# A change to a kernel

A Trainium2 kernel in raw Bass. Each change is traced through the code before it is run; then its result is given, and at the end why.

## The inputs

From the reference program:

~~~python
D_MODEL = 1024
BATCH = 1
SEQ = 256
DEPTH = 1
CHUNK = 64
Q_BLOCK = 128
EPS = 1e-6
FOX_HEADS = 8
FOX_HEAD_DIM = 64
FOX_WIDTH = FOX_HEADS * FOX_HEAD_DIM
GDN_HEADS = 4
GDN_HEAD_DIM = 128
GDN_WIDTH = GDN_HEADS * GDN_HEAD_DIM
CONV_WIDTH = 4
MIX_WIDTH = FOX_WIDTH + GDN_WIDTH
IN_SPLITS = (FOX_WIDTH, FOX_WIDTH, FOX_WIDTH, FOX_HEADS,
             GDN_WIDTH, GDN_WIDTH, GDN_WIDTH,
             GDN_HEADS, GDN_HEADS, GDN_WIDTH)
IN_WIDTH = 3 * FOX_WIDTH + FOX_HEADS + 4 * GDN_WIDTH + 2 * GDN_HEADS
MEM_LEN = 256
XA_HEADS = 4
XA_HEAD_DIM = D_MODEL // XA_HEADS
N_EXPERTS = 32
TOP_K = 4
D_EXPERT = D_MODEL
SWIGLU_LIMIT = 7.0
SWIGLU_ALPHA = 1.702
kernel_name = "hybrid_fox_gdn_xattn_moe_block"
_drawn_inputs = setup_inputs
def setup_inputs(seed: int = 0) -> dict:
    key = jax.random.key(seed)
    ks = jax.random.split(key, 32)
    L, D, F, E = DEPTH, D_MODEL, D_EXPERT, N_EXPERTS
    def nrm(k, shape, scale):
        return jax.random.normal(k, shape, jnp.float32) * scale
    def gain(k, shape):
        return 1.0 + 0.02 * jax.random.normal(k, shape, jnp.float32)
    dt = jnp.exp(jax.random.uniform(ks[9], (L, GDN_HEADS), jnp.float32, math.log(1e-3), math.log(1e-1)))
    return {
        "x": nrm(ks[0], (BATCH, SEQ, D), 1.0),
        "mem": nrm(ks[1], (BATCH, MEM_LEN, D), 1.0),
        "mix_norm": gain(ks[2], (L, D)),
        "w_in": nrm(ks[3], (L, D, IN_WIDTH), D ** -0.5),
        "b_forget": 3.0 + nrm(ks[4], (L, FOX_HEADS), 1.0),
        "fox_q_gain": gain(ks[5], (L, FOX_HEAD_DIM)),
        "fox_k_gain": gain(ks[6], (L, FOX_HEAD_DIM)),
        "fox_out_gain": gain(ks[7], (L, FOX_HEADS, FOX_HEAD_DIM)),
        "gdn_conv_w": nrm(ks[8], (L, 3 * GDN_WIDTH, CONV_WIDTH), CONV_WIDTH ** -0.5),
        "gdn_a_log": jnp.log(jax.random.uniform(ks[10], (L, GDN_HEADS), jnp.float32, 1.0, 16.0)),
        "gdn_dt_bias": dt + jnp.log(-jnp.expm1(-dt)),
        "gdn_out_gain": gain(ks[11], (L, GDN_HEAD_DIM)),
        "w_out": nrm(ks[12], (L, MIX_WIDTH, D), MIX_WIDTH ** -0.5),
        "xattn_norm": gain(ks[13], (L, D)),
        "mem_norm": gain(ks[14], (L, D)),
        "w_xq": nrm(ks[15], (L, D, D), D ** -0.5),
        "w_xkv": nrm(ks[16], (L, D, 2 * D), D ** -0.5),
        "xq_gain": gain(ks[17], (L, XA_HEAD_DIM)),
        "xk_gain": gain(ks[18], (L, XA_HEAD_DIM)),
        "w_xo": nrm(ks[19], (L, D, D), D ** -0.5),
        "moe_norm": gain(ks[20], (L, D)),
        "w_router": nrm(ks[21], (L, D, E), D ** -0.5),
        "b_router": nrm(ks[22], (L, E), 0.01),
        "w_gate_up": nrm(ks[23], (L, E, D, 2 * F), D ** -0.5),
        "b_gate_up": nrm(ks[24], (L, E, 2 * F), 0.01),
        "w_down": nrm(ks[25], (L, E, F, D), F ** -0.5),
        "b_down": nrm(ks[26], (L, E, D), 0.01),
    }
def setup_inputs(seed=0):
    import zlib
    import numpy as np
    out = dict(_drawn_inputs(seed))
    spreads = {}
    factors = {'gdn_out_gain': 2.936,
     'xattn_norm': 5.588,
     'mem_norm': 4.444,
     'xq_gain': 3.614,
     'xk_gain': 8.0,
     'b_gate_up': 42.085,
     'b_down': 48.46,
     'moe_norm': 5.89,
     'b_router': 8.0}
    for name, (base, spread) in spreads.items():
        noise = np.random.default_rng([zlib.crc32(name.encode()), seed]).standard_normal(out[name].shape)
        drawn = base * np.exp(spread * noise) if base else spread * noise
        out[name] = __import__('jax').numpy.asarray(drawn.astype(out[name].dtype))
    for name, factor in factors.items():
        out[name] = (out[name] * factor).astype(out[name].dtype)
    return out
~~~

## The kernel

This version passes the check below. Parts that the changes do not touch are left out, as marked.

~~~python
from contextlib import ExitStack
import concourse.bass as bass
from concourse import mybir
F32 = mybir.dt.float32
I32 = mybir.dt.int32
ALU = mybir.AluOpType
ACT = mybir.ActivationFunctionType
AX = mybir.AxisListType
P = 128
T = 256
TB = T // P
D = 1024
KD = D // P
EPS = 1e-6
FH, FD = 8, 64
GH, GD = 4, 128
CONV = 4
CHUNK = 64
XH, XD = 4, 256
NE, TOPK = 32, 4
# ... lines 21 to 30 left out
WIDE = 512
# ... lines 32 to 35 left out
PRE_FILLS = 17
JOB_FILLS = 12
def layer_kernel(nc, x, mem, mix_norm, w_in, b_forget, fox_q_gain, fox_k_gain, fox_out_gain,
# ... lines 39 to 42 left out
    with ctx:
        def sb(name, shape, dt=F32):
            return ctx.enter_context(nc.sbuf_tensor(name, shape, dt))
        def sem(name):
            return ctx.enter_context(nc.semaphore(name))
        ring = sb("ring", [P, OWN * SLOT])
        xs = sb("xs", [P, TB, D])
        hn = sb("hn", [P, TB, D])
        hT = sb("hT", [P, KD, T])
        mixT = sb("mixT", [P, KD, T])
        kvx = sb("kvx", [P, 4096])
        early = sb("early", [P, 4096])
        work = sb("work", [P, 7936])
        ident = sb("ident", [P, P])
        prefix = sb("prefix", [P, P])
        ones = sb("ones", [P, P])
        cprefix = sb("cprefix", [P, P])
        cones = sb("cones", [P, P])
# ... lines 61 to 66 left out
        fqk_gain = sb("fqk_gain", [P, 2])
        fout_gain = sb("fout_gain", [P, 4])
        gout_gain = sb("gout_gain", [P, 1])
        conv_w = sb("conv_w", [P, 12, CONV])
        gate_b = sb("gate_b", [P, 12])
        alog = sb("alog", [P, GH])
        brt = sb("brt", [P, NE])
        x_gain = sb("x_gain", [P, 2, 2])
        wsm = sb("wsm", [P, KD, 16])
        wr = sb("wr", [P, KD, NE])
        ss = sb("ss", [P, 8])
        rs = sb("rs", [P, 8])
# ... lines 79 to 90 left out
        frs = sb("frs", [P, TB, FH])
        grs = sb("grs", [P, TB, GH])
        xmx = sb("xmx", [P, XH, 2])
        xsum = sb("xsum", [P, XH, 2])
# ... lines 95 to 104 left out
        eps = sb("eps", [P, 1])
        flag = sb("flag", [P, 1], I32)
        ps = [ctx.enter_context(nc.psum_tensor(f"ps{i}", [P, WIDE], F32)) for i in range(8)]
        def cut(buf, base, *shape):
            n = 1
            for s in shape:
                n *= s
            v = buf[:, base:base + n]
            if len(shape) == 2:
                v = v.rearrange("p (a b) -> p a b", a=shape[0])
            if len(shape) == 3:
                v = v.rearrange("p (a b c) -> p a b c", a=shape[0], b=shape[1])
            return v
        kxT = cut(kvx, 0, KD, T)
        vx = cut(kvx, 2048, TB, D)
        mn = cut(early, 0, TB, D)
        mT = cut(early, 2048, KD, T)
        kbn = cut(early, 0, TB, GH, P)
        vb = cut(early, 1024, TB, GH, P)
        fqT = cut(work, 0, 4, T)
        fqz = mixT[:, :, :]
        fkT = cut(work, 1024, 4, T)
# ... lines 127 to 132 left out
        rn = cut(work, 7424, 2, T)
        G0 = PRE * SLOT
        raw = cut(ring, G0, 12, T + CONV - 1 + 1)
        cv = cut(ring, G0 + 3120, 12, T)
# ... lines 137 to 141 left out
        dec = cut(ring, G0 + 8240, TB, GH, P)
        AT = cut(ring, G0 + 9264, TB, GH, P)
        qkT = cut(ring, G0 + 10288, TB, GH, P)
        assert 11312 <= (OWN - PRE) * SLOT
        ATl = [cut(work, 0, TB, GH, P), cut(work, 1024, TB, GH, P)]
# ... lines 147 to 152 left out
        Sd = cut(ring, G0 + 512, GH, P)
# ... lines 154 to 161 stand in the diff
        uS = cut(work, 3072, 2, WIDE)
# ... lines 163 to 173 left out
        free = [sem(f"free{i}") for i in range(8)]
        s_mem, s_x = sem("mem_loaded"), [sem(f"x_loaded{tb}") for tb in range(TB)]
        s_par, s_par2 = sem("params_loaded"), sem("gate_weights_loaded")
        s_bgu = sem("expert_bias_loaded")
        s_const = sem("constants_built")
# ... lines 179 to 182 left out
        s_raw, s_sq, s_nrm = sem("projection_copied"), sem("squared"), sem("head_normed")
# ... lines 184 to 188 left out
        s_conv, s_silu = sem("conv_done"), sem("silu_done")
        s_garg, s_dec, s_kop, s_AT = (sem(n) for n in (
            "decay_argument", "decays_done", "gdn_operands", "gdn_matrices"))
# ... lines 192 to 194 left out
        s_xm, s_xe, s_xp, s_xpt, s_xo = (sem(n) for n in (
            "xattn_max", "xattn_exp", "xattn_probs", "xattn_probs_turned", "xattn_out"))
# ... lines 197 to 201 left out
        j_g, j_u, j_sg, j_a, j_T, j_aT = (sem(n) for n in (
            "job_gate", "job_up", "job_sigmoid", "job_act", "job_act_turn", "job_act_turned"))
        j_D, j_y, j_sc, j_add, j_ga, j_ct = (sem(n) for n in (
            "job_down", "job_rows_out", "job_scattered", "job_added", "job_gather", "job_weights_turn"))
        j_t = sem("job_product")
# ... lines 207 to 213 stand in the diff
        def plan(name, bank):
            turn[name] = (bank, uses[bank])
            uses[bank] += 1
        rot = [0]
        def plan_next(*names):
            for n in names:
                plan(n, rot[0] % 8)
                rot[0] += 1
        plan_next(*[f"xT{i}" for i in range(4)])
# ... lines 223 to 229 stand in the diff
                    plan(f"fcum{h // 2}", 6 + h // 2 % 2)
# ... lines 231 to 233 left out
        plan("fo0", 4)
# ... lines 235 to 248 stand in the diff
                        plan(f"Y{n}_{tb}", 2 + tb)
# ... lines 250 to 262 left out
        rot[0] = 0
# ... lines 264 to 278 stand in the diff
        plan_next("lg0", "lg1")
# ... lines 280 to 285 left out
        def into(pe, name):
            bank, before = turn[name]
            if before:
                pe.wait_ge(free[bank], before)
            return ps[bank]
        def filled(ins, name):
            ins.then_inc(full[turn[name][0]], 1)
        def bank_of(eng, name):
            bank, before = turn[name]
            eng.wait_ge(full[bank], before + 1)
            return ps[bank]
        def read(ins, name):
            ins.then_inc(free[turn[name][0]], 1)
# ... lines 299 to 319 left out
        def pre_w(pe, f):
            pe.wait_ge(landed[f % PRE], 16 * (f // PRE + 1))
            return slot(f % PRE).rearrange("p (k n) -> p k n", k=KD)
        def full_of(name):
            return full[turn[name][0]], turn[name][1] + 1
        def free_of(name):
            return free[turn[name][0]], turn[name][1] + 1
# ... lines 327 to 340 left out
        def _(sp):
            def pre_fill(f):
                if f >= PRE:
                    sp.wait_ge(*full_of(last_bank[f - PRE]))
                sp.dma_start(slot(f % PRE).rearrange("p (k n) -> p k n", k=KD), pre_fills[f]).then_inc(landed[f % PRE], 16)
# ... lines 346 to 363 left out
            def store(jobs):
                for n in range(2):
# ... lines 366 to 375 stand in the diff
                expert_fill(0, 0, m, 0, fresh=True)
            for f in range(PRE_FILLS - 3, PRE_FILLS):
                pre_fill(f)
            for m, name in ((6, "vx3"), (2, "qx3"), (7, f"xO{XH - 1}"), (0, "xo1"), (1, "xo3")):
                sp.wait_ge(*full_of(name))
# ... lines 381 to 403 left out
        def _(pool):
# ... lines 405 to 439 left out
            for n in range(len(LEVELS)):
                if n == 2:
                    pool.wait_ge(s_T0, 2)
                for tb in range(TB):
                    if n == 0:
                        pool.wait_ge(s_fo, TB)
                        pool.wait_ge(*free_of(f"kk{tb}"))
                        pool.wait_ge(*free_of(f"fT{tb}"))
                    if n >= 2:
                        pool.wait_ge(*full_of(f"X{n - 2}_{tb}"))
                    pool.tensor_tensor(ATl[n % 2][:, tb, :, :], AT[:, tb, :, :],
# ... lines 451 to 485 stand in the diff
                    for s, v in arrived[tb]:
                        act.wait_ge(s, v)
                    c = slice(cols + tb, cols + tb + 1)
# ... lines 489 to 506 stand in the diff
                        s, v = sq_read[i]
                        act.wait_ge(s, v)
                    act.wait_ge(s_raw, raws + i + 1)
                    ins = act.activation(sq[:, 2 * (i % 2):2 * (i % 2) + 2, :], b, ACT.Square)
                    read(ins, f"{name}{i}")
            act.wait_ge(s_gv, 2)
            act.wait_ge(*free_of("gate0"))
            act.wait_ge(*free_of("gate1"))
            link(act.activation(gabs[:, :, :], gv[:, :, 0:12], ACT.Abs))
            link(act.activation(gabs[:, :, :], gabs[:, :, :], ACT.Exp, scale=-1.0))
            act.activation(gln[:, :, :], gabs[:, :, :], ACT.Ln, bias=1.0).then_inc(s_gln, 1)
# ... lines 518 to 527 stand in the diff
                b = bank_of(act, f"fv{i}")
                read(act.activation(fv[:, i, :], b[:, :], ACT.Copy), f"fv{i}")
            for h in range(FH + 1):
                if h < FH:
# ... lines 532 to 534 left out
                    act.activation(fP[:, h % 2, 0:P], fS[:, h % 2, 0:P], ACT.Exp, bias=fmx[:, h, 0:1],
                                   accum_out=fsum[:, h, 0:1]).then_inc(s_fp, 1)
                    act.activation(fP[:, h % 2, P:3 * P], fS[:, h % 2, P:3 * P], ACT.Exp, bias=fmx[:, h, 1:2],
                                   accum_out=fsum[:, h, 1:2]).then_inc(s_fp, 1)
                if h >= 1:
# ... lines 540 to 542 left out
                    ins = act.activation(fPT[:, (h - 1) % 2, :], b[:, 0:3 * P], ACT.Copy)
# ... lines 544 to 550 stand in the diff
            for tb in range(TB):
                act.wait_ge(s_garg, 2 + tb)
# ... lines 553 to 581 stand in the diff
                    if n >= 2:
                        act.wait_ge(*full_of(f"YT{n - 1}_{tb}"))
# ... lines 584 to 592 left out
            for tb in range(TB):
# ... lines 594 to 627 stand in the diff
                act.activation(rt[:, tb, 3, :], lg[:, tb, :], ACT.Exp, bias=rcol[:, tb, 3:4]).then_inc(s_re, 1)
# ... lines 629 to 657 left out
        def _(dve):
            V = nc.vector
            steps = [0]
            def link(ins):
                steps[0] += 1
                ins.then_inc(s_dv, 1)
                dve.wait_ge(s_dv, steps[0])
            rooted = [0]
            def root_wait():
                rooted[0] += 1
                dve.wait_ge(s_root, rooted[0])
            def norm_rows(src, dst, cols, blocks=range(TB)):
# ... lines 670 to 676 stand in the diff
                    q, tb = i % 2, i // 2
# ... lines 678 to 685 left out
            dve.wait_ge(s_par, 16 * 14)
            for tb in range(TB):
                b = bank_of(dve, f"gate{tb}")
# ... lines 689 to 697 stand in the diff
                    ins = V.scalar_tensor_tensor(d, d, gain[c], r, ALU.mult, ALU.mult)
                    if c == tiles - 1:
                        ins.then_inc(s_nrm, 1)
                        dve.wait_ge(s_nrm, root)
# ... lines 702 to 711 left out
            V.reciprocal(beta[:, :, :], beta[:, :, :]).then_inc(s_nlf, 1)
# ... lines 713 to 720 stand in the diff
                    ins = V.scalar_tensor_tensor(d, fqT[r, 2 * i:2 * i + 2, :], fqk_gain[r, 0:1], rn[r, :, :],
                                                 ALU.mult, ALU.mult)
                    if half:
                        ins.then_inc(s_nrm, 1)
                        dve.wait_ge(s_nrm, i + 1)
# ... lines 726 to 757 left out
            for tb in range(TB):
# ... lines 759 to 761 left out
                dve.wait_ge(free[turn[f"fo{tb}"][0]], turn[f"fo{tb}"][1] + 1)
                if tb == 0:
                    dve.wait_ge(*full_of("fks1"))
# ... lines 765 to 771 stand in the diff
                read(V.tensor_copy(gcum[:, tb, :, :], b[:, 0:2 * GH].rearrange("p (a h) -> p a h", a=2)), f"GS{tb}")
                dve.wait_ge(free[turn[f"GS{tb}"][0]], turn[f"GS{tb}"][1] + 1)
            V.tensor_tensor(sc4[:, :, 2, :], gcum[:, :, 1, :], gcum[:, :, 0, :], ALU.subtract).then_inc(s_garg, 1)
            for tb in range(TB):
                b = bank_of(dve, f"GB{tb}")
                for h in range(GH):
                    ins = V.scalar_tensor_tensor(dec[:, tb, h, :], b[:, P * h:P * h + P], gcum[:, tb, 0, h:h + 1],
                                                 dmask[:, :], ALU.subtract, ALU.add)
                    if h < GH - 1:
                        link(ins)
# ... lines 782 to 787 stand in the diff
                for c in range(1, CONV):
                    ins = V.scalar_tensor_tensor(cv[:, i, :], raw[:, i, c:c + T], conv_w[:, i, c:c + 1], cv[:, i, :],
                                                 ALU.mult, ALU.add)
                    if c < CONV - 1:
# ... lines 792 to 801 stand in the diff
# ... lines 802 to 804 left out
            for tb in range(TB):
                dve.wait_ge(*free_of(f"bB{tb}"))
# ... lines 807 to 817 left out
            for tb in range(TB):
                b = bank_of(dve, f"qk{tb}")[:, :].rearrange("p (h c) -> p h c", h=GH)
                read(V.tensor_tensor(qkT[:, tb, :, :], b, dec[:, tb, :, :], ALU.mult), f"qk{tb}")
# ... lines 821 to 827 stand in the diff
                dve.wait_ge(s_lvl, tb + 1)
# ... lines 829 to 834 stand in the diff
                        b = bank_of(dve, f"Y{n}_{tb}")[:, :].rearrange("p (h c) -> p h c", h=GH)
                        dve.wait_ge(*free_of(f"X0_{tb}" if n == 1 else f"Y{n - 1}_{tb}"))
# ... lines 837 to 843 left out
            for c in range(4):
# ... lines 845 to 847 left out
                if c < 3:
                    b = bank_of(dve, f"S{c}")[:, :].rearrange("p (h d) -> p h d", h=GH)
                    if c:
# ... lines 851 to 853 left out
                        dve.wait_ge(*(full_of(f"go{tb}") if c % 2 else (s_os, c // 2 + 1)))
# ... lines 855 to 857 left out
            for tb in range(TB):
# ... lines 859 to 865 stand in the diff
                dve.wait_ge(free[turn[f"go{tb}"][0]], turn[f"go{tb}"][1] + 1)
# ... lines 867 to 871 left out
            def residual(name, banks=range(4)):
                for i in banks:
                    b = bank_of(dve, f"{name}{i}")
                    n0 = WIDE * (i // 2)
                    dst = xs[:, i % 2, n0:n0 + WIDE]
                    read(V.tensor_tensor(dst, dst, b[:, :], ALU.add), f"{name}{i}")
                for i in banks:
                    dve.wait_ge(*free_of(f"{name}{i}"))
            residual("wo")
            norm_rows(xs, hn, 0)
# ... lines 882 to 899 stand in the diff
# ... lines 900 to 1008 left out
        def _(pe):
            M = nc.tensor
            def turn_rows(src, name, ready, banks=range(4)):
                for i in banks:
# ... lines 1013 to 1015 left out
                    for k in range(4):
# ... lines 1017 to 1024 stand in the diff
                            ins = M.matmul(b[:, T * c:T * c + T], w[:, k, P * (2 * i + c):P * (2 * i + c) + P], rhsT[:, k, :],
                                           start=(k == 0), stop=(k == KD - 1))
                    filled(ins, f"{name}{i0 + i}")
# ... lines 1028 to 1032 left out
            def evacuated(name):
                pe.wait_ge(*free_of(name))
# ... lines 1035 to 1044 left out
            def sumsq(name, src, i, width):
                b = into(pe, f"{name}{i}")
                q = sq[:, 2 * (i % 2):2 * (i % 2) + 2, :].rearrange("p a t -> p (a t)")
                if width == 1:
                    M.matmul(b[:, 0:T], ones[:, :], q[:, 0:T], start=True, stop=False)
                    ins = M.matmul(b[:, 0:T], ones[:, :], q[:, T:2 * T], start=False, stop=True)
                else:
                    ins = M.matmul(b[:, :], src[:, :], q, start=True, stop=True)
# ... lines 1053 to 1069 stand in the diff
            w = pre_w(pe, 2)
# ... lines 1071 to 1113 left out
            for name, src, rhs in (("GB", gg, cprefix), ("bB", beta, ident)):
                for tb in range(TB):
                    b = into(pe, f"{name}{tb}")
                    for h in range(GH):
# ... lines 1118 to 1128 stand in the diff
            for tb in range(TB):
# ... lines 1130 to 1147 left out
            for tb in range(TB):
                for name, src in (("ktok", gk), ("vtok", gvT)):
                    b = into(pe, f"{name}{tb}")
                    for h in range(GH):
# ... lines 1152 to 1167 stand in the diff
                    if n == 1:
# ... lines 1169 to 1261 left out
                values_part(1, tb, 0, KD)
# ... lines 1263 to 1303 stand in the diff
            token_bank(w, mixT, "xo0", 0)
# ... lines 1305 to 1470 left out
~~~

## The check

Each version is built for the chip and then run in the instruction-level simulator with its race detector on. The run must end, and the outputs must be finite and agree with the reference within bounds. A version can fail by a data race, a semaphore race, a deadlock, NaN or inf, wrong values, a read of memory that it has not written, or a refusal by the build. The simulator fills memory that was never written with NaN and refuses most reads of bytes that still belong to an earlier tile.

## Change 1, to the kernel above

~~~diff
--- before.py
+++ after.py
@@ -154,8 +154,8 @@
         go = cut(ring, G0 + 1024, TB, GH * GD)
         gsq = cut(ring, G0 + 2048, 1, GH * GD)
         qxT = cut(work, 0, KD, T)
-        xP = cut(work, 2048, 2, 2 * T)
-        xPT = cut(work, 3072, 2, 2 * T)
+        xP = cut(work, 2048, XH, 2 * T)
+        xPT = cut(work, 4096, 2, 2 * T)
         hgT = cut(work, 0, KD, P)
         actT = cut(work, 1024, KF, P)
         gS = cut(work, 2048, 2, WIDE)
@@ -207,7 +207,7 @@
         s_pv, s_os, s_T0, s_bdn = (sem(n) for n in (
             "fox_values_used", "gdn_state_read", "inverse_start", "down_bias_loaded"))
         s_ident, s_gain = sem("identity_built"), sem("norm_gains_loaded")
-        s_arg, s_root = sem("root_argument"), sem("root_taken")
+        s_arg, s_ln, s_root = sem("root_argument"), sem("logarithm_taken"), sem("inverse_root_taken")
         s_out = sem("stored")
         turn = {}
         uses = [0] * 8
@@ -223,7 +223,7 @@
         plan_next("gate0", "gate1")
         plan_next("fq0", "fq1")
         plan_next(*[f"mT{i}" for i in range(4)])
-        plan_next("fk0", "fk1", "cumT0", "cumT1", "fqs0", "fqs1", "fks0", "fks1", "fv0", "fv1")
+        plan_next("fqs0", "fqs1", "fk0", "fk1", "cumT0", "cumT1", "fks0", "fks1", "fv0", "fv1")
         for h in range(FH + 2):
             if h < FH:
                 if h % 2 == 0:
@@ -235,14 +235,15 @@
         plan("fo1", 5)
         rot[0] = 0
         plan_next("GS0", "GS1", "GB0", "GB1", "bB0", "bB1")
-        plan_next(*[f"gr{i}" for i in range(6)])
-        plan_next(*[f"gs{i}" for i in range(4)])
+        plan_next(*[f"gr{i}" for i in range(5)])
+        plan_next("gs0", "gs1", "gr5", "gs2", "gs3")
         plan_next("z0", "z1", "fT0", "fT1", "kx0", "kx1")
         plan_next("kk0", "kk1", "ktok0", "vtok0", "ktok1", "vtok1", "qk0", "qk1")
-        plan_next("kx2", "kx3", "kxs0", "kxs1", "kxs2", "kxs3")
+        plan_next("kxs0", "kxs1", "X0_0", "X0_1", "kx2", "kx3", "kxs2", "kxs3")
         for n in range(len(LEVELS)):
-            plan(f"X{n}_0", 0)
-            plan(f"X{n}_1", 1)
+            if n:
+                plan(f"X{n}_0", 0)
+                plan(f"X{n}_1", 1)
             if n > 0:
                 for tb in range(TB):
                     if n < len(LEVELS) - 1:
@@ -264,15 +265,11 @@
         plan_next(*[f"wo{i}" for i in range(4)])
         plan_next("vx2", "vx3")
         plan_next(*[f"h2T{i}" for i in range(4)])
-        plan_next(*[f"qx{i}" for i in range(4)])
-        plan_next(*[f"qxs{i}" for i in range(4)])
-        for h in range(XH + 2):
-            if h < XH:
-                plan(f"xS{h}", h % 2)
-            if 1 <= h <= XH:
-                plan(f"xPT{h - 1}", 2 + (h - 1) % 2)
-            if 2 <= h:
-                plan(f"xO{h - 2}", 4 + (h - 2) % 2)
+        plan_next("qx0", "qx1", "qx2", "qxs0", "qxs1", "qx3", "qxs2", "qxs3")
+        for h in range(XH):
+            plan(f"xS{h}", (0, 1, 6, 7)[h])
+            plan(f"xPT{h}", 2 + h % 2)
+            plan(f"xO{h}", 4 + h % 2)
         rot[0] = 0
         plan_next(*[f"xo{i}" for i in range(4)])
         plan_next(*[f"h3T{i}" for i in range(4)])
@@ -366,10 +363,28 @@
                     sp.wait_ge(j_add, 4 * jobs - 2 + 2 * n)
                     c = slice(WIDE * n, WIDE * n + WIDE)
                     sp.dma_start(out_v[:, :, c], xs[:, :, c]).then_inc(s_out, 16)
-            for f in range(PRE_FILLS - 3):
-                if f == 0:
-                    for tb in range(TB):
-                        sp.wait_ge(s_x[tb], 16)
+            def load(dst, src, s=s_par):
+                sp.dma_start(dst, src, allow_slow_non_contiguous=True).then_inc(s, 16)
+            for tb in range(TB):
+                load(xs[:, tb, :], x[0, P * tb:P * tb + P, :], s_x[tb])
+            for tb in range(TB):
+                sp.wait_ge(s_x[tb], 16)
+            pre_fill(0)
+            load(mn, mem[0].rearrange("(t p) d -> p t d", p=P), s_mem)
+            for i, g in enumerate((fox_q_gain, fox_k_gain)):
+                load(fqk_gain[0:FD, i:i + 1], g[0].rearrange("(p o) -> p o", o=1))
+                load(fqk_gain[FD:P, i:i + 1], g[0].rearrange("(p o) -> p o", o=1))
+            load(fout_gain[:, :], fox_out_gain[0].rearrange("(j a) d -> (a d) j", a=2))
+            load(gout_gain[:, :], gdn_out_gain[0].rearrange("(p o) -> p o", o=1))
+            load(conv_w[:, :, :], gdn_conv_w[0].rearrange("(j p) k -> p j k", p=P))
+            load(gate_b[:, 0:FH], b_forget[0:1, :].to_broadcast([P, FH]))
+            load(gate_b[:, FH:12], gdn_dt_bias[0:1, :].to_broadcast([P, GH]))
+            load(alog[:, :], gdn_a_log[0:1, :].to_broadcast([P, GH]))
+            load(brt[:, :], b_router[0:1, :].to_broadcast([P, NE]))
+            for i, g in enumerate((xq_gain, xk_gain)):
+                load(x_gain[:, i, :], g[0].rearrange("(j p) -> p j", p=P))
+            load(wr[:, :, :], w_router[0].rearrange("(p k) n -> p k n", k=KD))
+            for f in range(1, PRE_FILLS - 3):
                 pre_fill(f)
             sp.wait_ge(*free_of("gT1"))
             for m in range(PRE, OWN):
@@ -451,35 +466,28 @@
                                        lmask[:, n:n + 1, :].to_broadcast([P, GH, P]), ALU.mult).then_inc(s_lvl, 1)
         @block.scalar
         def _(act):
-            def load(dst, src, s=s_par):
+            def load(dst, src, s):
                 act.dma_start(dst, src, allow_slow_non_contiguous=True).then_inc(s, 16)
-            for tb in range(TB):
-                load(xs[:, tb, :], x[0, P * tb:P * tb + P, :], s_x[tb])
             for i, g in enumerate((mix_norm, mem_norm, xattn_norm, moe_norm)):
                 load(gains[:, i, :], g[0].rearrange("(p k) -> p k", k=KD), s_gain)
             load(wsm[:, :, 0:8], w_in_v[:, :, FF:FF + 8], s_par2)
             load(wsm[:, :, 8:16], w_in_v[:, :, GA:GA + 8], s_par2)
-            load(mn, mem[0].rearrange("(t p) d -> p t d", p=P), s_mem)
-            for i, g in enumerate((fox_q_gain, fox_k_gain)):
-                load(fqk_gain[0:FD, i:i + 1], g[0].rearrange("(p o) -> p o", o=1))
-                load(fqk_gain[FD:P, i:i + 1], g[0].rearrange("(p o) -> p o", o=1))
-            load(fout_gain[:, :], fox_out_gain[0].rearrange("(j a) d -> (a d) j", a=2))
-            load(gout_gain[:, :], gdn_out_gain[0].rearrange("(p o) -> p o", o=1))
-            load(conv_w[:, :, :], gdn_conv_w[0].rearrange("(j p) k -> p j k", p=P))
-            load(gate_b[:, 0:FH], b_forget[0:1, :].to_broadcast([P, FH]))
-            load(gate_b[:, FH:12], gdn_dt_bias[0:1, :].to_broadcast([P, GH]))
-            load(alog[:, :], gdn_a_log[0:1, :].to_broadcast([P, GH]))
-            load(brt[:, :], b_router[0:1, :].to_broadcast([P, NE]))
-            for i, g in enumerate((xq_gain, xk_gain)):
-                load(x_gain[:, i, :], g[0].rearrange("(j p) -> p j", p=P))
-            load(wr[:, :, :], w_router[0].rearrange("(p k) n -> p k n", k=KD))
             steps = [0]
             def link(ins):
                 steps[0] += 1
                 ins.then_inc(s_ac, 1)
                 act.wait_ge(s_ac, steps[0])
-            def root(dst, src, n):
-                return act.activation(dst, src, ACT.Sqrt, scale=1.0 / n, bias=eps[:, 0:1])
+            powers = [0]
+            def inverse_root(dst, src, n, name=None):
+                ins = act.activation(dst, src, ACT.Ln, scale=1.0 / n, bias=eps[:, 0:1])
+                if name:
+                    read(ins, name)
+                    act.wait_ge(*free_of(name))
+                else:
+                    ins.then_inc(s_ln, 1)
+                    powers[0] += 1
+                    act.wait_ge(s_ln, powers[0])
+                act.activation(dst, dst, ACT.Exp, scale=-0.5).then_inc(s_root, 1)
             squares = [0]
             def root_mean_squares(src, junk, cols, arrived):
                 for tb in range(TB):
@@ -489,18 +497,19 @@
                     act.activation(junk[:, tb, :], src[:, tb, :], ACT.Square, accum_out=ss[:, c]).then_inc(s_ss, 1)
                     squares[0] += 1
                     act.wait_ge(s_ss, squares[0])
-                    root(rs[:, c], ss[:, c], D).then_inc(s_root, 1)
+                    inverse_root(rs[:, c], ss[:, c], D)
             def head_roots(name, i, n, before, tiles=2):
                 b = bank_of(act, f"{name}{i}")
-                if before:
+                if before > 0:
                     act.wait_ge(s_nrm, before)
-                read(root(rn[:, 0:tiles, :], b[:, 0:tiles * T].rearrange("p (a t) -> p a t", a=tiles), n), f"{name}{i}")
+                r = rn[:, :, :] if tiles == 2 else rn[:, i % 2:i % 2 + 1, :]
+                inverse_root(r, b[:, 0:tiles * T].rearrange("p (a t) -> p a t", a=tiles), n, f"{name}{i}")
             act.wait_ge(s_ident, 1)
             junk = cut(kvx, 0, TB, D)
             root_mean_squares(xs, junk, 2, [[(s_x[tb], 16)] for tb in range(TB)])
             root_mean_squares(mn, junk, 0, [[(s_mem, 16)], []])
-            def project(name, dst, n, sq_read, raws):
-                for i in range(n):
+            def project(name, dst, banks, sq_read, raws):
+                for i in banks:
                     b = bank_of(act, f"{name}{i}")[:, :].rearrange("p (a t) -> p a t", a=2)
                     act.activation(dst[:, 2 * i:2 * i + 2, :], b, ACT.Copy).then_inc(s_raw, 1)
                     if sq_read[i] is not None:
@@ -518,10 +527,10 @@
             act.activation(beta[:, :, :], gv[:, :, 12:16], ACT.Exp, scale=-1.0).then_inc(s_gln, 1)
             act.wait_ge(s_par, 16 * 14)
             act.activation(ea[:, :], alog[:, :], ACT.Exp).then_inc(s_gln, 1)
-            project("fq", fqT, 2, [None, None], 0)
-            project("fk", fkT, 2, [full_of("fqs0"), full_of("fqs1")], 2)
+            project("fq", fqT, range(2), [None, None], 0)
             for i in range(2):
                 head_roots("fqs", i, FD, i)
+            project("fk", fkT, range(2), [full_of("fqs0"), full_of("fqs1")], 2)
             for i in range(2):
                 head_roots("fks", i, FD, 2 + i)
             for i in range(2):
@@ -544,7 +553,7 @@
                     read(ins, f"fPT{h - 1}")
             for tb in range(TB):
                 act.wait_ge(s_arg, tb + 1)
-                root(frs[:, tb, :], frs[:, tb, :], FD).then_inc(s_root, 1)
+                inverse_root(frs[:, tb, :], frs[:, tb, :], FD)
             act.wait_ge(s_garg, 1)
             act.activation(sc4[:, :, 0, :], gcum[:, :, 0, :], ACT.Exp).then_inc(s_dec, 1)
             act.activation(sc4[:, :, 2, :], sc4[:, :, 2, :], ACT.Exp).then_inc(s_dec, 1)
@@ -553,29 +562,35 @@
                 b = bank_of(act, f"GB{tb}")
                 read(act.activation(expG[:, tb, :, :], b[:, :].rearrange("p (h c) -> p h c", h=GH), ACT.Exp), f"GB{tb}")
                 act.activation(dec[:, tb, :, :], dec[:, tb, :, :], ACT.Exp).then_inc(s_dec, 1)
-            for i in range(6):
+            def raw_in(i):
                 b = bank_of(act, f"gr{i}")[:, :].rearrange("p (a t) -> p a t", a=2)
                 read(act.activation(raw[:, 2 * i:2 * i + 2, CONV - 1:CONV - 1 + T], b, ACT.Copy), f"gr{i}")
-            for i in range(2):
+            def silu(i):
                 act.wait_ge(s_conv, 4 * i + 4)
                 act.activation(cv[:, 4 * i:4 * i + 4, :], cv[:, 4 * i:4 * i + 4, :], ACT.Silu).then_inc(s_silu, 1)
             for i in range(4):
-                act.wait_ge(s_silu, i // 2 + 1)
+                raw_in(i)
+            for i in range(4):
+                if i % 2 == 0:
+                    silu(i // 2)
+                    act.wait_ge(s_silu, i // 2 + 1)
                 if i == 0:
                     act.wait_ge(s_fo, TB)
                 if i >= 2:
                     act.wait_ge(*full_of(f"gs{i - 2}"))
                 act.activation(sq[:, 2 * (i % 2):2 * (i % 2) + 2, :], cv[:, 2 * i:2 * i + 2, :], ACT.Square).then_inc(s_sq, 1)
-            act.wait_ge(s_conv, 12)
-            act.activation(cv[:, 8:12, :], cv[:, 8:12, :], ACT.Silu).then_inc(s_silu, 1)
+                if i % 2:
+                    raw_in(4 + i // 2)
             for i in range(4):
                 head_roots("gs", i, 1.0, 4 + i)
+            silu(2)
             for i in range(2):
                 b = bank_of(act, f"z{i}")
                 read(act.activation(zs[:, i, :], b[:, :], ACT.Silu), f"z{i}")
-            project("kx", kxT, 4, [full_of("gs2"), full_of("gs3"), full_of("kxs0"), full_of("kxs1")], 4)
-            for i in range(4):
-                head_roots("kxs", i, XD, 8 + i, tiles=1)
+            for i0 in (0, 2):
+                project("kx", kxT, range(i0, i0 + 2), [full_of("gs2"), full_of("gs3"), full_of("kxs0"), full_of("kxs1")], 4)
+                for i in (i0, i0 + 1):
+                    head_roots("kxs", i, XD, 8 + i - 1, tiles=1)
             for n in range(1, len(LEVELS)):
                 for tb in range(TB):
                     b = bank_of(act, f"X{n}_{tb}")
@@ -594,34 +609,44 @@
                 b = bank_of(act, f"go{tb}")
                 act.activation(gsq[:, 0, :], b[:, :], ACT.Square).then_inc(s_gsq, 1)
                 act.wait_ge(s_gsq, 2 * tb + 2)
-                root(grs[:, tb, :], grs[:, tb, :], GD).then_inc(s_root, 1)
+                inverse_root(grs[:, tb, :], grs[:, tb, :], GD)
             root_mean_squares(xs, cut(work, 0, TB, D), 0, [[free_of(f"wo{tb}"), free_of(f"wo{2 + tb}")] for tb in range(TB)])
             memory_values(2)
             memory_values(3)
-            project("qx", qxT, 4, [full_of("kxs2"), full_of("kxs3"), full_of("qxs0"), full_of("qxs1")], 8)
+            qx_read = [full_of("kxs2"), full_of("kxs3"), full_of("qxs0"), full_of("qxs1")]
+            project("qx", qxT, range(2), qx_read, 8)
             for i in range(4):
-                head_roots("qxs", i, XD, 12 + i, tiles=1)
-            for h in range(XH + 2):
-                if h < XH:
-                    act.wait_ge(s_xm, h + 1)
-                    b = bank_of(act, f"xS{h}")[:, :].rearrange("p (a t) -> p a t", a=2)
-                    if h >= 2:
-                        act.wait_ge(*full_of(f"xPT{h - 2}"))
-                    for qb in range(2):
-                        ins = act.activation(xP[:, h % 2, T * qb:T * qb + T], b[:, qb, :], ACT.Exp, scale=XD ** -0.5,
-                                             bias=xmx[:, h, qb:qb + 1], accum_out=xsum[:, h, qb:qb + 1])
-                        if qb:
-                            read(ins, f"xS{h}")
-                        else:
-                            ins.then_inc(s_xe, 1)
-                if 1 <= h <= XH:
-                    b = bank_of(act, f"xPT{h - 1}")
-                    if h >= 3:
-                        act.wait_ge(*full_of(f"xO{h - 3}"))
-                    read(act.activation(xPT[:, (h - 1) % 2, :], b[:, :], ACT.Copy), f"xPT{h - 1}")
+                if i < 2:
+                    head_roots("qxs", i, XD, 12 + i - 1, tiles=1)
+                    project("qx", qxT, [2 + i], qx_read, 8)
+            for i in range(2, 4):
+                head_roots("qxs", i, XD, 12 + i - 1, tiles=1)
+            def exps(h):
+                act.wait_ge(s_xm, h + 1)
+                b = bank_of(act, f"xS{h}")[:, :].rearrange("p (a t) -> p a t", a=2)
+                for qb in range(2):
+                    ins = act.activation(xP[:, h, T * qb:T * qb + T], b[:, qb, :], ACT.Exp, scale=XD ** -0.5,
+                                         bias=xmx[:, h, qb:qb + 1], accum_out=xsum[:, h, qb:qb + 1])
+                    if qb:
+                        read(ins, f"xS{h}")
+                    else:
+                        ins.then_inc(s_xe, 1)
+            def turned_probs(h):
+                b = bank_of(act, f"xPT{h}")
                 if h >= 2:
-                    b = bank_of(act, f"xO{h - 2}")[:, :].rearrange("p (a t) -> p a t", a=2)
-                    read(act.activation(mixT[:, 2 * (h - 2):2 * (h - 2) + 2, :], b, ACT.Copy), f"xO{h - 2}")
+                    act.wait_ge(*full_of(f"xO{h - 2}"))
+                read(act.activation(xPT[:, h % 2, :], b[:, :], ACT.Copy), f"xPT{h}")
+            def outputs(h):
+                b = bank_of(act, f"xO{h}")[:, :].rearrange("p (a t) -> p a t", a=2)
+                read(act.activation(mixT[:, 2 * h:2 * h + 2, :], b, ACT.Copy), f"xO{h}")
+            for step, h in (("S", 0), ("S", 1), ("S", 2), ("T", 0), ("S", 3), ("T", 1), ("O", 0), ("T", 2), ("O", 1),
+                            ("T", 3), ("O", 2), ("O", 3)):
+                if step == "S":
+                    exps(h)
+                elif step == "T":
+                    turned_probs(h)
+                else:
+                    outputs(h)
             root_mean_squares(xs, cut(work, 2048, TB, D), 4, [[free_of(f"xo{tb}"), free_of(f"xo{2 + tb}")] for tb in range(TB)])
             for tb in range(TB):
                 act.wait_ge(s_lg, tb + 1)
@@ -670,7 +695,6 @@
                 for tb in blocks:
                     root_wait()
                     r = rs[:, cols + tb:cols + tb + 1]
-                    link(V.reciprocal(r, r))
                     V.tensor_scalar(dst[:, tb, :], src[:, tb, :], r, None, ALU.mult).then_inc(s_hn, 1)
             def turned(name, dst, gain, banks=range(4)):
                 for i in banks:
@@ -689,9 +713,8 @@
                 V.tensor_tensor(gv[:, tb, 0:12], b[:, 0:12], gate_b[:, :], ALU.add).then_inc(s_gv, 1)
                 read(V.tensor_copy(gv[:, tb, 12:16], b[:, 12:16]), f"gate{tb}")
             def head_norm(name, i, dst, gain, tiles, root):
-                dve.wait_ge(*free_of(f"{name}{i}"))
-                r = rn[:, 0:2 // tiles, :]
-                link(V.reciprocal(r, r))
+                root_wait()
+                r = rn[:, :, :] if tiles == 1 else rn[:, i % 2:i % 2 + 1, :]
                 for c in range(tiles):
                     n = 2 // tiles
                     d = dst[:, 2 * i + c:2 * i + c + n, :]
@@ -713,8 +736,7 @@
             dve.wait_ge(s_nlf, 2)
             turned("mT", mT, 1)
             for i in range(2):
-                dve.wait_ge(*free_of(f"fqs{i}"))
-                link(V.reciprocal(rn[:, :, :], rn[:, :, :]))
+                root_wait()
                 for half in range(2):
                     r = slice(FD * half, FD * half + FD)
                     d = fqz.rearrange("p (t a) n -> p t a n", a=2)[r, 2 * i:2 * i + 2, half, :]
@@ -765,7 +787,6 @@
                 link(V.tensor_tensor(fsq.rearrange("p (h d) -> p h d", h=FH), o, o, ALU.mult))
                 V.tensor_reduce(frs[:, tb, :], fsq.rearrange("p (h d) -> p h d", h=FH), AX.X, ALU.add).then_inc(s_arg, 1)
                 root_wait()
-                link(V.reciprocal(frs[:, tb, :], frs[:, tb, :]))
                 V.tensor_tensor(o, o, frs[:, tb, :].unsqueeze(2).to_broadcast([P, FH, FD]), ALU.mult).then_inc(s_fo, 1)
             for tb in range(TB):
                 b = bank_of(dve, f"GS{tb}")
@@ -782,6 +803,11 @@
                     else:
                         ins.then_inc(s_garg, 1)
             for i in range(12):
+                if i == 4:
+                    for tb in range(TB):
+                        dve.wait_ge(s_dec, 3 + tb)
+                        b = bank_of(dve, f"bB{tb}")[:, :].rearrange("p (h c) -> p h c", h=GH)
+                        read(V.tensor_tensor(AT[:, tb, :, :], b, dec[:, tb, :, :], ALU.mult), f"bB{tb}")
                 if i % 2 == 0:
                     dve.wait_ge(free[turn[f"gr{i // 2}"][0]], turn[f"gr{i // 2}"][1] + 1)
                 link(V.tensor_scalar(cv[:, i, :], raw[:, i, 0:T], conv_w[:, i, 0:1], None, ALU.mult))
@@ -792,10 +818,6 @@
                         link(ins)
                     else:
                         ins.then_inc(s_conv, 1)
-            for tb in range(TB):
-                dve.wait_ge(s_dec, 3 + tb)
-                b = bank_of(dve, f"bB{tb}")[:, :].rearrange("p (h c) -> p h c", h=GH)
-                read(V.tensor_tensor(AT[:, tb, :, :], b, dec[:, tb, :, :], ALU.mult), f"bB{tb}")
             for i in range(4):
                 head_norm("gs", i, cv, [GD ** -0.5 if i < 2 else 1.0], 1, 5 + i)
             for tb in range(TB):
@@ -821,7 +843,7 @@
             for tb in range(TB):
                 V.tensor_tensor(qd[:, :, P * tb:P * tb + P], gq[:, :, P * tb:P * tb + P], expG[:, tb, :, :],
                                 ALU.mult).then_inc(s_kop, 1)
-            for i in range(4):
+            def key_norms(i):
                 head_norm("kxs", i, kxT, [x_gain[:, 1, c:c + 1] for c in range(2)], 2, 9 + i)
             idb = ident[:, :].unsqueeze(1).to_broadcast([P, GH, P])
             for tb in range(TB):
@@ -829,6 +851,8 @@
                 V.tensor_tensor(TiT[:, tb, :, :], idb, ATl[0][:, tb, :, :], ALU.subtract).then_inc(s_T0, 1)
                 b = bank_of(dve, f"X0_{tb}")[:, :].rearrange("p (h c) -> p h c", h=GH)
                 read(V.tensor_tensor(Ti[:, tb, :, :], idb, b, ALU.subtract), f"X0_{tb}")
+            for i in range(4):
+                key_norms(i)
             for n in range(1, len(LEVELS)):
                 for tb in range(TB):
                     if n < len(LEVELS) - 1:
@@ -859,7 +883,6 @@
                 dve.wait_ge(s_gsq, 2 * tb + 1)
                 V.tensor_reduce(grs[:, tb, :], gsq[:, 0, :].rearrange("p (h d) -> p h d", h=GH), AX.X, ALU.add).then_inc(s_gsq, 1)
                 root_wait()
-                link(V.reciprocal(grs[:, tb, :], grs[:, tb, :]))
                 b = bank_of(dve, f"go{tb}")[:, :].rearrange("p (h d) -> p h d", h=GH)
                 g = go[:, tb, :].rearrange("p (h d) -> p h d", h=GH)
                 read(V.tensor_tensor(g, b, grs[:, tb, :].unsqueeze(2).to_broadcast([P, GH, GD]), ALU.mult), f"go{tb}")
@@ -882,18 +905,24 @@
             turned("h2T", hT, 2)
             for i in range(4):
                 head_norm("qxs", i, qxT, [x_gain[:, 0, c:c + 1] for c in range(2)], 2, 13 + i)
-            for h in range(XH + 1):
-                if h < XH:
-                    b = bank_of(dve, f"xS{h}")[:, :].rearrange("p (a t) -> p a t", a=2)
-                    link(V.tensor_reduce(xmx[:, h, :], b, AX.X, ALU.max))
-                    V.tensor_scalar(xmx[:, h, :], xmx[:, h, :], -(XD ** -0.5), None, ALU.mult).then_inc(s_xm, 1)
-                if h:
-                    g = h - 1
-                    dve.wait_ge(s_xe, g + 1)
-                    dve.wait_ge(free[turn[f"xS{g}"][0]], turn[f"xS{g}"][1] + 1)
-                    link(V.reciprocal(xsum[:, g, :], xsum[:, g, :]))
-                    pv = xP[:, g % 2, :].rearrange("p (a t) -> p a t", a=2)
-                    V.tensor_tensor(pv, pv, xsum[:, g, :].unsqueeze(2).to_broadcast([P, 2, T]), ALU.mult).then_inc(s_xp, 1)
+            def row_max(h):
+                b = bank_of(dve, f"xS{h}")[:, :].rearrange("p (a t) -> p a t", a=2)
+                link(V.tensor_reduce(xmx[:, h, :], b, AX.X, ALU.max))
+                V.tensor_scalar(xmx[:, h, :], xmx[:, h, :], -(XD ** -0.5), None, ALU.mult).then_inc(s_xm, 1)
+            def over_sums(h):
+                dve.wait_ge(s_xe, h + 1)
+                dve.wait_ge(*free_of(f"xS{h}"))
+                link(V.reciprocal(xsum[:, h, :], xsum[:, h, :]))
+                pv = xP[:, h, :].rearrange("p (a t) -> p a t", a=2)
+                V.tensor_tensor(pv, pv, xsum[:, h, :].unsqueeze(2).to_broadcast([P, 2, T]), ALU.mult).then_inc(s_xp, 1)
+            row_max(0)
+            row_max(1)
+            over_sums(0)
+            row_max(2)
+            over_sums(1)
+            row_max(3)
+            over_sums(2)
+            over_sums(3)
             residual("xo", range(3))
             norm_rows(xs, hn, 4, [0])
             turned("h3T", hT, 3, range(2))
@@ -1017,8 +1046,8 @@
                         ins = M.transpose(b[:, P * k:P * k + P],
                                           src[:, tb, :].rearrange("p (d k) -> p k d", k=KD)[:, 4 * q + k, :], ident[:, :])
                     filled(ins, f"{name}{i}")
-            def channel_banks(w, rhsT, name, i0=0):
-                for i in range(2):
+            def channel_banks(w, rhsT, name, i0=0, banks=range(2)):
+                for i in banks:
                     b = into(pe, f"{name}{i0 + i}")
                     for c in range(2):
                         for k in range(KD):
@@ -1053,17 +1082,17 @@
                 filled(ins, f"{name}{i}")
             channel_banks(pre_w(pe, 0), hT, "fq")
             turn_rows(mn, "mT", 3)
+            pe.wait_ge(s_const, 1)
+            for i in range(2):
+                evacuated(f"fq{i}")
+                sumsq("fqs", cones, i, 2)
             channel_banks(pre_w(pe, 1), hT, "fk")
-            pe.wait_ge(s_const, 1)
             pe.wait_ge(s_nlf, 2)
             b = into(pe, "cumT0")
             filled(M.matmul(b[:, 0:FH], prefix[:, :], nlf[:, 0, :], start=True, stop=True), "cumT0")
             b = into(pe, "cumT1")
             M.matmul(b[:, 0:FH], ones[:, :], nlf[:, 0, :], start=True, stop=False)
             filled(M.matmul(b[:, 0:FH], prefix[:, :], nlf[:, 1, :], start=False, stop=True), "cumT1")
-            for i in range(2):
-                evacuated(f"fq{i}")
-                sumsq("fqs", cones, i, 2)
             for i in range(2):
                 evacuated(f"fk{i}")
                 sumsq("fks", cones, i, 2)
@@ -1118,11 +1147,14 @@
                         ins = M.matmul(b[:, P * h:P * h + P], src[:, tb, h:h + 1].to_broadcast([P, P]), rhs[:, :],
                                        start=True, stop=True)
                     filled(ins, f"{name}{tb}")
-            for c in range(3):
+            for c in range(2):
                 channel_banks(pre_w(pe, 3 + c), hT, "gr", 2 * c)
-            for i in range(4):
-                pe.wait_ge(s_sq, i + 1)
-                sumsq("gs", ones, i, 2)
+            w = pre_w(pe, 5)
+            for half in range(2):
+                channel_banks(w, hT, "gr", 4, [half])
+                for i in (2 * half, 2 * half + 1):
+                    pe.wait_ge(s_sq, i + 1)
+                    sumsq("gs", ones, i, 2)
             w = pre_w(pe, 6)
             for tb in range(TB):
                 token_bank(w, hT, f"z{tb}", tb)
@@ -1152,16 +1184,19 @@
                         ins = M.transpose(b[:, P * h:P * h + P], src[:, h, P * tb:P * tb + P], ident[:, :])
                     filled(ins, f"{name}{tb}")
             key_products("qk", gq)
-            channel_banks(pre_w(pe, 8), mT, "kx", 2)
-            for i in range(4):
+            for i in range(2):
                 evacuated(f"kx{i}")
                 sumsq("kxs", ones, i, 1)
             for tb in range(TB):
                 pe.wait_ge(s_lvl, tb + 1)
                 b = into(pe, f"X0_{tb}")
                 for h in range(GH):
-                    ins = M.matmul(b[:, P * h:P * h + P], ATl[0][:, tb, h, :], ident[:, :], start=True, stop=True)
+                    ins = M.transpose(b[:, P * h:P * h + P], ATl[0][:, tb, h, :], ident[:, :])
                 filled(ins, f"X0_{tb}")
+            channel_banks(pre_w(pe, 8), mT, "kx", 2)
+            for i in range(2, 4):
+                evacuated(f"kx{i}")
+                sumsq("kxs", ones, i, 1)
             for n in range(1, len(LEVELS)):
                 for tb in range(TB):
                     pe.wait_ge(s_lvl, 2 * n + tb + 1)
@@ -1263,41 +1298,51 @@
             turn_rows(hn, "h2T", 5)
             for i in range(4):
                 evacuated(f"h2T{i}")
-            for c in range(2):
-                channel_banks(pre_w(pe, 13 + c), hT, "qx", 2 * c)
-                for i in (2 * c, 2 * c + 1):
+            channel_banks(pre_w(pe, 13), hT, "qx")
+            w = pre_w(pe, 14)
+            for half in range(2):
+                channel_banks(w, hT, "qx", 2, [half])
+                for i in (0, 1) if half == 0 else (2, 3):
                     evacuated(f"qx{i}")
                     sumsq("qxs", ones, i, 1)
-            pe.wait_ge(s_nrm, 16)
-            for h in range(XH + 2):
-                if h < XH:
-                    b = into(pe, f"xS{h}")
+            def scores(h):
+                pe.wait_ge(s_nrm, 13 + h)
+                b = into(pe, f"xS{h}")
+                for qb in range(2):
+                    for c in range(2):
+                        ins = M.matmul(b[:, T * qb:T * qb + T], qxT[:, 2 * h + c, P * qb:P * qb + P], kxT[:, 2 * h + c, :],
+                                       start=(c == 0), stop=(c == 1))
+                filled(ins, f"xS{h}")
+            def turn_probs(h):
+                pe.wait_ge(s_xp, h + 1)
+                b = into(pe, f"xPT{h}")
+                for mb in range(2):
                     for qb in range(2):
-                        for c in range(2):
-                            ins = M.matmul(b[:, T * qb:T * qb + T], qxT[:, 2 * h + c, P * qb:P * qb + P], kxT[:, 2 * h + c, :],
-                                           start=(c == 0), stop=(c == 1))
-                    filled(ins, f"xS{h}")
-                if 1 <= h <= XH:
-                    g = h - 1
-                    pe.wait_ge(s_xp, h)
-                    b = into(pe, f"xPT{g}")
+                        ins = M.transpose(b[:, T * mb + P * qb:T * mb + P * qb + P],
+                                          xP[:, h, T * qb + P * mb:T * qb + P * mb + P], ident[:, :])
+                filled(ins, f"xPT{h}")
+            def weighted_values(h):
+                evacuated(f"xPT{h}")
+                b = into(pe, f"xO{h}")
+                for c in range(2):
                     for mb in range(2):
-                        for qb in range(2):
-                            ins = M.transpose(b[:, T * mb + P * qb:T * mb + P * qb + P],
-                                              xP[:, g % 2, T * qb + P * mb:T * qb + P * mb + P], ident[:, :])
-                    filled(ins, f"xPT{g}")
-                if h >= 2:
-                    g = h - 2
-                    if g == 0:
-                        evacuated("vx2")
-                        evacuated("vx3")
-                    evacuated(f"xPT{g}")
-                    b = into(pe, f"xO{g}")
-                    for c in range(2):
-                        for mb in range(2):
-                            ins = M.matmul(b[:, T * c:T * c + T], vx[:, mb, XD * g + P * c:XD * g + P * c + P],
-                                           xPT[:, g % 2, T * mb:T * mb + T], start=(mb == 0), stop=(mb == 1))
-                    filled(ins, f"xO{g}")
+                        ins = M.matmul(b[:, T * c:T * c + T], vx[:, mb, XD * h + P * c:XD * h + P * c + P],
+                                       xPT[:, h % 2, T * mb:T * mb + T], start=(mb == 0), stop=(mb == 1))
+                filled(ins, f"xO{h}")
+            evacuated("vx2")
+            evacuated("vx3")
+            scores(0)
+            scores(1)
+            scores(2)
+            turn_probs(0)
+            scores(3)
+            turn_probs(1)
+            weighted_values(0)
+            turn_probs(2)
+            weighted_values(1)
+            turn_probs(3)
+            weighted_values(2)
+            weighted_values(3)
             for g in range(XH):
                 evacuated(f"xO{g}")
             w = pre_w(pe, 15)
~~~

### Trace

1. Hunks in order.
   - Views: `xP` grows to four slots, work 2048..4096. `xPT` moves to work 4096..5120.
   - Semaphores: `s_ln` is added.
   - Bank plan: fqs moves before fk, gr5 between gs1 and gs2, kxs0/kxs1/X0 before kx2/kx3. The qx group is reordered, and xS uses banks 0, 1, 6, 7.
   - SP: takes the x, mem and `s_par` loads from ACT.
   - ACT: `root` becomes `inverse_root` (Ln, then Exp with scale -0.5). rn is used by halves for kxs and qxs. raw/silu/square, kx, qx and cross attention are reordered.
   - DVE: reciprocals go, and `root_wait` replaces the free waits. The bB product moves into the convolution loop, key norms move after X0, and attention becomes helpers.
   - PE: matching reorders. X0 uses `transpose`. `s_nrm` 16 becomes 13+h.

2. Parameter count. SP issues on `s_par` 4 (fqk) + fout + gout + conv + 2 gate_b + alog + brt + 2 x_gain + wr = 14, and `wait_ge(s_par, 16 * 14)` needs all of them. x and mem keep `s_x` and `s_mem`. SP blocks only on its own `s_x` before `pre_fill(0)`, so nothing cyclic starts there. The three printed ACT loads all pass `s`.

3. `inverse_root`. Exp's read of what Ln wrote on the same engine needs a wait or an explicit drain here, since the Trainium skill's VectorE page reports a ScalarE accumulator output read stale with no semaphore between. Unnamed path: Ln increments `s_ln`, `powers` becomes 1, 2, ..., and ACT waits before Exp. Named path: Ln increments the bank's free semaphore, and ACT waits for that exact value. Exp of -0.5·ln(mean+eps) is the reciprocal root, so dropping DVE's reciprocal gives the same value. The argument is positive because eps is added.

4. Do `s_root` numbers match on both sides? ACT: rows 2, mem 2, fqs 2, fks 2, frs 2, gs 4, kxs 4, grs 2, rows 2, qxs 4, rows. DVE follows the same sequence: norm_rows, fqs, (fks, hidden lines), frs, gs, kxs, grs, norm_rows, qxs. X0 sits between gs and kxs and takes no root. frs comes before gs on both. The numbering agrees as far as printed.

5. rn reuse. Norm counts are fqs 1-2, fks 3-4, gs 5-8, kxs 9-12, qxs 13-16.
   - kxs0 waits `8 + 0 - 1` = 7 and overwrites rn half 0, yet gs3 (norm 8) reads both halves. Is that a race?
   - ACT first needs `bank_of(kxs0)`. kxs0 is in bank 6 after kk0, and PE issues it after `key_products("qk", gq)`, ktok and kk. kk and ktok consume gk, which is cv 4..7 and includes gs3's result, so a wait for norm 8 must precede them; that wait is in lines left out. The printed qk multiply on DVE also follows the gs norms, though it frees banks 4 and 5, not 6.
   - The order therefore runs gs3 norm, PE, kxs0 full, ACT.
   - kxs1 waits 8, kxs2 waits 9 (reader of half 0), kxs3 waits 10. qxs0 waits 11, which is kxs2, the last user of half 0. qxs1 waits 12, qxs2 13, qxs3 14. Both sides index `i % 2`; the 1-tile ACT shape [P,1,256] equals DVE's `n`=1.

6. Front order. Banks: mT 0-3, fqs 4,5 after gate, fk 6,7 after fq, cumT 0,1, fks 2,3, fv 4,5. PE issues fq, mT, fqs, fk, cumT, fks in that order. ACT runs fq, fqs0, then waits norm 1 for fqs1. DVE reaches fqs after mT, which PE has already issued. fk's squares wait for full fqs0/fqs1. No cycle forms.

7. Convolution stage. Banks: GS 0,1; GB 2,3; bB 4,5; gr0..gr4 = 6,7,0,1,2; gs0 3, gs1 4, gr5 5, gs2 6, gs3 7; z 0,1; fT 2,3; kx0,1 4,5; kk 6,7; ktok0, vtok0, ktok1, vtok1 0-3; qk 4,5.
   - gs1 needs bB0 freed. DVE frees it at i=4, needing `s_dec` 3 and 4, which ACT posts before `raw_in(0)`.
   - First trip: ACT copies gr0..gr3, silu(0) at `s_conv` 4, squares 0 and 1, then raw_in(4). PE has issued gr4 before waiting `s_sq` 1.
   - Middle: silu(1) needs conv 8, from gr2 and gr3. Square 2 waits gs0; square 3 waits gs1; raw_in(5) needs gr5, which PE issues after gs1.
   - Last: gs2 and gs3 use `s_sq` 3 and 4. Roots follow, and DVE's norms follow conv 12 from gr5. silu(2) then finds `s_conv` 12 met. It closes without a loop.

8. Key stage. kxs0,1 banks 6,7; X0 banks 0,1; kx2,3 banks 2,3; kxs2,3 banks 4,5. qk0 waits for kx0 in bank 4, freed by ACT's square before ACT waits for kxs0. X0 waits `s_lvl`, from the pool and not from key norms. DVE reads X0, then runs key_norms(0), which gives norm 9 that kxs2 waits for. PE has kx2 after X0. kx2's square waits full kxs0. Level 1 reuses banks 0 and 1 through `into`. `M.transpose` of the ATl block gives the same in.T as the matmul with identity, fp32 to fp32 PSUM.

9. Query stage. Banks: wo 0-3, vx2,3 4,5, h2T 6,7,0,1, qx0 2, qx1 3, qx2 4, qxs0 5, qxs1 6, qx3 7, qxs2 0, qxs3 1. PE: qx0, qx1, qx2, qxs0, qxs1, qx3, qxs2, qxs3. ACT: qx0, qx1, root qxs0, qx2, root qxs1, qx3, the rest. qx2's square waits qxs0, qx3's waits qxs1, with `s_raw` 11 and 12. SP's wait on qx3 still covers weight 14's last use.

10. Attention. xS 0,1,6,7, xPT 2,3, xO 4,5. scores(h) waits 13+h, exactly its query norm; kxT's norms are earlier.
    - PE S0 S1 S2 t0 S3 t1 w0 t2 w1 t3 w2 w3.
    - DVE m0 m1 o0 m2 o1 m3 o2 o3. m3 needs S3, which follows t0, which needs o0, already before it.
    - ACT T2 waits xO0 full before reusing xPT slot 0; w2's bank is freed by O0, which precedes T2. w3 needs O1, which precedes T3.
    - xP has a slot per head, so the removed xPT wait in exps has no reuse to guard. The later junk at work 2048..4096 follows T3, hence PE's last read of xP.
    - xo 0-3 and h3T 4-7 wait for the last xS, xPT and xO reads by `into`.

11. `xPT` at work 4096..5120 fits under 7424, where rn begins. Earlier GDN occupants finish before wo. Other views there are left out, so no overlap can be shown.

12. Weighing: each reordered queue was followed without a cycle, and every bank turn matches PE order. The riskiest new access is kxs0's Ln into rn with the weak wait 7. It is closed by `b = bank_of(act, f"{name}{i}")`, which chains behind PE's use of the normalised keys. The forecast is a pass, with residual doubt over hidden work views and the hidden norm-8 wait.

Verdict before the run: it passes the check (chance of passing: 85 in 100).

### Result

The version passed the check.

## Why change 1 passed

A near version deadlocked:

~~~text
DeadlockException: Deadlock detected!
simulate(): machine quiescent with 50 timeline(s) still parked — deadlock:
  core 0 I-1515: parked on SemWait { wait: SyncWait { sync_type: semaphore, id: 129, ant_name: Some("free5"), wait_mode: sem_ge_imm, wait_value: Some(6), wait_reg: None }, receive_overhead_ns: 7 }
  core 0 I-2879: parked on SemWait { wait: SyncWait { sync_type: semaphore, id: 128, ant_name: Some("free4"), wait_mode: sem_ge_imm, wait_value: Some(5), wait_reg: None }, receive_overhead_ns: 29 }
[cut]
~~~

From that version to this one:

~~~diff
--- before.py
+++ after.py
@@ -804,4 +804,9 @@
                         ins.then_inc(s_garg, 1)
             for i in range(12):
+                if i == 4:
+                    for tb in range(TB):
+                        dve.wait_ge(s_dec, 3 + tb)
+                        b = bank_of(dve, f"bB{tb}")[:, :].rearrange("p (h c) -> p h c", h=GH)
+                        read(V.tensor_tensor(AT[:, tb, :, :], b, dec[:, tb, :, :], ALU.mult), f"bB{tb}")
                 if i % 2 == 0:
                     dve.wait_ge(free[turn[f"gr{i // 2}"][0]], turn[f"gr{i // 2}"][1] + 1)
@@ -814,8 +819,4 @@
                     else:
                         ins.then_inc(s_conv, 1)
-            for tb in range(TB):
-                dve.wait_ge(s_dec, 3 + tb)
-                b = bank_of(dve, f"bB{tb}")[:, :].rearrange("p (h c) -> p h c", h=GH)
-                read(V.tensor_tensor(AT[:, tb, :, :], b, dec[:, tb, :, :], ALU.mult), f"bB{tb}")
             for i in range(4):
                 head_norm("gs", i, cv, [GD ** -0.5 if i < 2 else 1.0], 1, 5 + i)
~~~

The riskiest reorder is in the convolution stage. The plan puts bB0 and bB1 in banks 4 and 5, then gs1 in 4 and gr5 in 5. PE issues gs0 and gs1 before the half that fills gr5. `into` makes gs1 wait for bB0's read: the printed turns on bank 4 are gate0, fqs0, fv0, fo0, bB0, so gs1 waits for free4 at 5.

In the near version DVE read bB only after all twelve convolution tiles. At i=10 it waits for gr5's release, the sixth on bank 5 (gate1, fqs1, fv1, fo1, bB1, gr5): free5 at 6. PE could not issue gr5, because it stood at gs1 waiting for free4 at 5. Only DVE's later bB0 read could supply that. The two parked waits carry exactly these values; that they are DVE's and PE's is likely from the counts, since the message names no engine.

`if i == 4:` breaks the cycle. By then DVE needs only gr0 and gr1, and the decays it waits for, `s_dec` 3 and 4, are posted by ACT before `raw_in(0)`. Reading bB there releases bank 4 for gs1 and bank 5 for gr5, and both precede the i=10 wait. The rule, that a bank's next filler waits for its previous reader, comes from the code's `into`.

On a chip. No chip run of this version is shown, and a pass in the simulator leaves that open.

The trace in hindsight. The forecast was right. Step 7 decided it: "gs1 needs bB0 freed. DVE frees it at i=4" is the line whose absence deadlocks the near version. It did not add that gr5 needs bB1 in bank 5. Recounted, the bank turns, the fourteen parameter loads and the norm waits 7 to 14 hold.

Step 5's wait for norm 8 and step 11's "Earlier GDN occupants finish before wo" rest on left-out lines. The pass settles both doubts for the simulator only. Step 12 ranked the rn overwrite as riskiest, whereas the near version's run points to the bank turns of step 7.

To carry over. When a PE fill is moved behind others in a fixed bank rotation, list for each fill the previous reader of its bank, and check that this reader's engine reaches that read before it waits on any later fill of the same queue.
